# A change to a kernel

A Trainium2 kernel in Tile. Each change is traced through the code before it is run; then its result is given, and at the end why.

## The inputs

From the reference program:

~~~python
D_MODEL = 1024
BATCH = 1
SEQ = 512
DEPTH = 2
CHUNK = 64
Q_BLOCK = 128
N_MIXERS = 2
MEM_LEN = 256
MEM_WIDTH = D_MODEL // 4
MEM_HEADS = 4
MEM_HEAD_DIM = MEM_WIDTH // MEM_HEADS
TOKEN_WIDTH = D_MODEL - MEM_WIDTH
MIX_WIDTH = TOKEN_WIDTH + MEM_WIDTH
DIFF_HEAD_DIM = 64
DIFF_HEADS = TOKEN_WIDTH // (2 * DIFF_HEAD_DIM)
DIFF_PROJ = 3 * TOKEN_WIDTH + MEM_WIDTH
GLA_HEADS = 4
GLA_V_DIM = TOKEN_WIDTH // GLA_HEADS
GLA_K_DIM = GLA_V_DIM // 2
GLA_GATE_RANK = 16
GLA_GATE_TAU = 16.0
GLA_PROJ = 2 * GLA_HEADS * GLA_K_DIM + 2 * TOKEN_WIDTH + GLA_GATE_RANK + MEM_WIDTH
REL_BUCKETS = 32
REL_MAX_DIST = 128
D_FF = ((8 * D_MODEL // 3 + 127) // 128) * 128
CONV_WIDTH = 3
EPS = 1e-6
N_DIFF_LAYERS = (DEPTH + N_MIXERS - 1) // N_MIXERS
N_GLA_LAYERS = DEPTH // N_MIXERS
kernel_name = 'hybrid_diffattn_gla_memxattn_convffn'
_drawn_inputs = setup_inputs
def setup_inputs(seed: int = 0) -> dict:
    key = jax.random.key(seed)
    ks = jax.random.split(key, 21)
    f32 = jnp.float32
    def nrm(k, shape, scale):
        return jax.random.normal(k, shape, f32) * scale
    def gain(k, shape):
        return 1.0 + 0.05 * jax.random.normal(k, shape, f32)
    return {
        'x': nrm(ks[0], (BATCH, SEQ, D_MODEL), 1.0),
        'mem': nrm(ks[1], (BATCH, MEM_LEN, D_MODEL), 1.0),
        'rel_bias': nrm(ks[2], (REL_BUCKETS, DIFF_HEADS), 0.5),
        'attn_norm': gain(ks[3], (DEPTH, D_MODEL)),
        'ffn_norm': gain(ks[4], (DEPTH, D_MODEL)),
        'mem_norm': gain(ks[5], (DEPTH, D_MODEL)),
        'w_in_diff': nrm(ks[6], (N_DIFF_LAYERS, D_MODEL, DIFF_PROJ), D_MODEL ** -0.5),
        'diff_qk_norm': gain(ks[7], (N_DIFF_LAYERS, 2, DIFF_HEAD_DIM)),
        'diff_lambda': nrm(ks[8], (N_DIFF_LAYERS, 4, DIFF_HEAD_DIM), 0.1),
        'diff_out_norm': gain(ks[9], (N_DIFF_LAYERS, 2 * DIFF_HEAD_DIM)),
        'w_in_gla': nrm(ks[10], (N_GLA_LAYERS, D_MODEL, GLA_PROJ), D_MODEL ** -0.5),
        'gla_gate_w': nrm(ks[11], (N_GLA_LAYERS, GLA_GATE_RANK, GLA_HEADS * GLA_K_DIM), GLA_GATE_RANK ** -0.5),
        'gla_gate_b': nrm(ks[12], (N_GLA_LAYERS, GLA_HEADS * GLA_K_DIM), 0.1),
        'gla_out_norm': gain(ks[13], (N_GLA_LAYERS, GLA_V_DIM)),
        'w_mem_kv': nrm(ks[14], (DEPTH, D_MODEL, 2 * MEM_WIDTH), D_MODEL ** -0.5),
        'mem_qk_norm': gain(ks[15], (DEPTH, 2, MEM_HEAD_DIM)),
        'w_out': nrm(ks[16], (DEPTH, MIX_WIDTH, D_MODEL), MIX_WIDTH ** -0.5),
        'w_up': nrm(ks[17], (DEPTH, D_MODEL, 2 * D_FF), D_MODEL ** -0.5),
        'conv_w': nrm(ks[18], (DEPTH, CONV_WIDTH, 2 * D_FF), CONV_WIDTH ** -0.5),
        'conv_b': nrm(ks[19], (DEPTH, 2 * D_FF), 0.02),
        'w_down': nrm(ks[20], (DEPTH, D_FF, D_MODEL), D_FF ** -0.5),
    }
def setup_inputs(seed=0):
    import zlib
    import numpy as np
    out = dict(_drawn_inputs(seed))
    spreads = {}
    factors = {'mem_norm': 8.0,
     'gla_gate_b': 3.493,
     'gla_out_norm': 12.316,
     'mem_qk_norm': 8.0,
     'conv_b': 2.956}
    for name, (base, spread) in spreads.items():
        noise = np.random.default_rng([zlib.crc32(name.encode()), seed]).standard_normal(out[name].shape)
        drawn = base * np.exp(spread * noise) if base else spread * noise
        out[name] = __import__('jax').numpy.asarray(drawn.astype(out[name].dtype))
    for name, factor in factors.items():
        out[name] = (out[name] * factor).astype(out[name].dtype)
    return out
~~~

## The kernel

This version passes the check below. Parts that the changes do not touch are left out, as marked.

~~~python
import math
from bisect import bisect
from collections import deque
from contextlib import ExitStack
from itertools import cycle
import concourse.bass as bass
import concourse.tile as tile
from concourse import mybir
from concourse._compat import with_exitstack
F32 = mybir.dt.float32
F32R = mybir.dt.float32r
I32 = mybir.dt.int32
AF = mybir.ActivationFunctionType
ALU = mybir.AluOpType
AX = mybir.AxisListType
PSUM = bass.MemoryType.PSUM
DRAM = bass.MemoryType.DRAM
D = 1024
S = 512
KT = D // 128
NB = S // 128
MEM = 256
DFF = 2816
NJ = 2 * DFF // 128
EPS = 1e-6
LAM_INIT = 0.8 - 0.6 * math.exp(-0.3 * 0)
WTILE = 1024
HALVES = (6, 5)
XS = 36
WB = 6
TOGETHER = (((0, 2), (0, 0)), ((0, 3),), ((0, 1), (1, 1)), ((1, 2), (1, 0)), ((1, 3),))
NT = 3 * len(TOGETHER)
VNAMES = ('v0', 'v0', 'v2')
SCRIPT = """
# ... lines 35 to 41 left out
    L7 M8 3.5 T6 F0 3.64 b0
    V5 T7 8.42 V6 s1 N5 N4 F1
    L9 V7 P4 b2 4.45 T8 T9 s2 3.0
    L10 V8 3.55 X P5 q0
    L11 b3 V9 T10 4.2
    L12 F2 V10 s3 T11 3.8 q1 k0
    L13 3.15 l0 V11 T12 3.65
    L14 F3 t0 3.3 V12 T13 t1 l1 3.9 T14 l2 t2 2.3 O k1 t3 s4 l3 v0 t4 V13 V14 t6 t5 1.3 t7 F4 v1 s5 F5 6.15 ! 4.55
"""
ORDER = (('v', 0), ('qk', 1), ('kv', 0), ('qk', 2), ('vm', 2), ('kv', 1))
GLA = ("""
# ... lines 53 to 71 left out
PASS = ([[(0, (0, 1, 2)), (1, (0, 1, 2)), (2, (0, 1, 2)), (3, (0, 1, 2))],
# ... lines 73 to 75 left out
def _pieces():
    plan = []
    def piece(key, name, i, ks, *ranges):
        plan.append((key, name, i, ks, ranges))
    for l in range(2):
# ... lines 81 to 95 left out
        else:
            w = "w_in_gla"
            piece(("gm", 1), w, 0, K8, (2304, 2576))
            for c in range(5):
                piece(("g", c), w, 0, K8, (512 * c, min(512 * c + 512, 2304)))
        for i, part in enumerate(PASS[l]):
            for c, ks in part:
                piece(("o", l, i, c), "w_out", l, ks, (256 * c, 256 * c + 256))
        base = 0
        for nq in HALVES:
            for q in range(base, base + nq):
                piece(("ua", l, q), "w_up", l, K8, (256 * q, 256 * q + 256))
                piece(("ug", l, q), "w_up", l, K8, (DFF + 256 * q, DFF + 256 * q + 256))
            for c in range(4):
                piece(("dn", l, base, c), "w_down", l, tuple(range(2 * base, 2 * base + 2 * nq)),
                      (256 * c, 256 * c + 256))
            base += nq
    return plan
def _blocks():
    out = []
    for key, name, i, ks, ranges in _pieces():
        w = sum(b - a for a, b in ranges)
        step = WTILE // w
        out.append([(name, i, ks[j:j + step], ranges, w) for j in range(0, len(ks), step)])
    return out
class Filler:
    def __init__(self):
        self.q = deque()
        self.credit = 0.0
    def add(self, cost, fn):
        self.q.append((cost, fn))
    def mark(self, name):
        self.q.append((0.0, name))
    def _pop(self):
        cost, fn = self.q.popleft()
        if isinstance(fn, str):
            return fn
        fn()
        self.credit -= cost
        return None
    def fill(self, us):
        self.credit = min(self.credit, 0.0) + us
        while self.q and (self.credit > 0 or isinstance(self.q[0][1], str)):
            self._pop()
    def need(self, name):
        if any(fn == name for _, fn in self.q):
            credit = self.credit
            while self._pop() != name:
                pass
            self.credit = credit
    def flush(self):
        while self.q:
            self._pop()
        self.credit = 0.0
@with_exitstack
def trunk(ctx, tc, head_d, x_t, mem_t, wpack, cols_a_d, cols_d, conv_d, gate_d, rel_bias, diff_lambda, consts, onehot, out):
    nc = tc.nc
    mm = nc.tensor.matmul
    V, A, G = nc.vector, nc.scalar, nc.gpsimd
    perm = ctx.enter_context(tc.tile_pool(name="perm", bufs=1))
    xs = ctx.enter_context(tc.tile_pool(name="xs", bufs=1))
    wp = ctx.enter_context(tc.tile_pool(name="wp", bufs=2))
    cp = ctx.enter_context(tc.tile_pool(name="cp", bufs=4))
    ps = ctx.enter_context(tc.tile_pool(name="ps", bufs=2, space=PSUM))
    dr = ctx.enter_context(tc.tile_pool(name="dr", bufs=1, space=DRAM))
    ctx.enter_context(tc.manual_schedule(engines={mybir.EngineType.PE}))
    def bank(tag):
        return ps.tile([128, 512], F32, name=f"ps_{tag}", tag=tag)
    def xtile():
        return xs.tile([128, S], F32, name="xt", tag="xs", bufs=XS)
    def split_tiles(pool=None, tag="xs", bufs=XS):
        pool = pool or xs
        return (pool.tile([128, S], F32R, name=tag + "h", tag=tag, bufs=bufs),
                pool.tile([128, S], F32R, name=tag + "l", tag=tag, bufs=bufs))
    def small(name, bufs=None):
        return cp.tile([128, 16], F32, name=name, tag=name, bufs=bufs)
    def blk(b, w=128):
        return slice(w * b, w * b + w)
    C = perm.tile([128, 536], F32, name="C")[:, :512]
    ident = C[:, 0:128]
    MP, MF = C[:, 128:256].bitcast(I32), C[:, 256:384].bitcast(I32)
    eps = perm.tile([128, 1], F32, name="eps")
    V.memset(eps, EPS)
    def transpose(dst, src):
        n = src.shape[0]
        nc.tensor.transpose(dst, src, ident[:n, :n])
    def tables(name):
        tc.keep_in_program_order(A.preload_act_table_set(name))
    def newton(v, y, t):
        V.tensor_mul(t, y, y)
        V.scalar_tensor_tensor(t, t, -0.5, v, op0=ALU.mult, op1=ALU.mult)
        V.scalar_tensor_tensor(y, t, 1.5, y, op0=ALU.add, op1=ALU.mult)
# ... lines 188 to 190 left out
        V.tensor_scalar(v, src, inv, EPS, op0=ALU.mult, op1=ALU.add)
# ... lines 192 to 203 left out
    plan, blocks, made = _pieces(), _blocks(), []
    at = [0]
    def split_weights(c, raw, hi, lo, pin=False):
        ins = A.copy(hi[:, c], raw[:, c])
        if pin:
            tc.keep_in_program_order(ins)
        V.tensor_sub(lo[:, c], raw[:, c], hi[:, c].bitcast(F32))
    def raw_tile():
        return wp.tile([128, WTILE], F32, name="raw", tag="raw", bufs=3)
    def load_raw(raw, n):
        nc.sync.dma_start(raw[:, :n], wpack[at[0], :, :n])
        at[0] += 1
        return raw
    order = [(i, len(b[2]), b[4]) for i, piece in enumerate(blocks) for b in piece]
    first_of = [sum(len(q) for q in blocks[:i]) for i in range(len(blocks) + 1)]
    done, raw_q = [0], deque()
    def ahead():
        while len(raw_q) < 3 and done[0] + len(raw_q) < len(order):
            _, n, w = order[done[0] + len(raw_q)]
            raw_q.append(load_raw(raw_tile(), n * w))
    def make_block(raws=None):
        i, n, w = order[done[0]]
        if raws is None:
            ahead()
            raw = raw_q.popleft()
        else:
            raw = raws.pop(0)
        done[0] += 1
        while len(made) <= i:
            made.append([])
        hi, lo = (wp.tile([128, WTILE], F32R, name=t, tag=t, bufs=WB) for t in ("whi", "wlo"))
        split_weights(slice(0, n * w), raw, hi, lo, i == 2)
        made[i] += [(hi[:, blk(j, w)], lo[:, blk(j, w)]) for j in range(n)]
        if raws is None:
            ahead()
    used = [0]
    def weights(key, by_block=False):
        i = used[0]
        assert plan[i][0] == key, (plan[i][0], key)
        limit = first_of[i] + WB if by_block else first_of[min(i + 2, len(plan))]
        while done[0] < min(max(limit, first_of[i + 1]), len(order)):
            make_block()
        used[0] += 1
        parts, made[i] = made[i], None
        return parts
    def freed(i, k):
        if k in [sum(len(b[2]) for b in blocks[i][:j + 1]) - 1 for j in range(len(blocks[i]))] and done[0] < len(order):
            make_block()
    def split(hi, lo, src, gain):
        A.activation(hi, src, AF.Copy, scale=gain)
        V.scalar_tensor_tensor(lo, src, gain, hi.bitcast(F32), op0=ALU.mult, op1=ALU.subtract)
    F = Filler()
    def gemm(sh, sl, nb, key, w, evac, hook=None, late=False, spare=False):
        got, open_ = [], {}
        piece = [q[0] for q in plan].index(key)
        def unit(b, k0, k1):
            if not got:
                got.extend(weights(key, True))
            if k0 == 0:
                open_[b] = bank("tp" if spare and b == 0 else "lg" if late and b > 1 else "mm")[:, :w]
            p = open_[b]
            for k in range(k0, k1):
# ... lines 266 to 278 left out
        for b, k in units:
            F.add(6 * w / 2370.0, lambda b=b, k=k: unit(b, k, k + 2))
    def product(p, parts, n, pairs, ids=None):
        ids = range(len(parts)) if ids is None else ids
        first, last = (ids[0], ids[-1]) if len(ids) == len(parts) else (0, len(parts) - 1)
        for i in ids:
            (hi, lo), (bh, bl) = parts[i], pairs[i]
            mm(p, hi[:, blk(n)], bh, start=i == first, stop=False)
            mm(p, hi[:, blk(n)], bl, start=False, stop=False)
            mm(p, lo[:, blk(n)], bh, start=False, stop=i == last)
    xT = [None] * KT
    xh, xl = [None] * KT, [None] * KT
    xres = dr.tile([KT, 128, S], F32, name="xres")
    bias_d = dr.tile([6, 640], F32, name="bias_d")
    cols_a = perm.tile([128, 32], F32, name="cols_a")
    cols = perm.tile([128, 26], F32, name="cols")
    cv = [perm.tile([128, 4, NJ], F32, name=f"cv{l}") for l in range(2)]
    nlam = perm.tile([128, 1], F32, name="nlam")
    kmT = [None, perm.tile([128, 2, MEM], F32, name="kmT1")]
    vm = [None, perm.tile([128, 2, MEM], F32, name="vm1")]
    r_x = perm.tile([128, 3, 4], F32, name="r_x")
    r_mem = perm.tile([128, 2], F32, name="r_mem")
    def col(i, t=cols):
        return t[:, i:i + 1]
    c_attn = lambda l, k: col(8 * l + k, cols_a)
    c_mem = lambda l, k: col(16 + 8 * l + k, cols_a)
    c_ffn = lambda l, k: col(8 * l + k)
# ... lines 306 to 310 left out
    def group_norm(pool, y, nb, ng, d, on_dve=False, pin=False):
        ss = small("ss")
        for b in range(0, nb, 2):
            sq = xtile()[:, :2 * ng * d]
            A.activation(sq, y[:, b:b + 2].rearrange("p b n -> p (b n)"), AF.Square)
            ins = V.reduce_sum(ss[:, b * ng:(b + 2) * ng], sq.rearrange("p (g d) -> p g d", d=d), axis=AX.X)
            if pin and b == 0:
                tc.keep_in_program_order(ins)
        r = rsqrt(ss[:, :nb * ng], nb * ng, 1.0 / d, on_dve)
        yv = y.rearrange("p b (g d) -> p (b g) d", d=d)
        V.tensor_mul(yv, yv, r.unsqueeze(2).to_broadcast([128, nb * ng, d]))
    def bias_parts(rb, rs):
        V.tensor_copy(rs[:64, :6], rb)
        V.tensor_sub(rs[32:64, :6], rb[32:64], rs[32:64, :6].bitcast(F32))
    def bias_rows(rs, oh):
        out = []
        for tag, c in (("lg", slice(0, 512)), ("tp", slice(512, 640))):
            p = bank(tag)[:, :c.stop - c.start]
            mm(p, rs, oh[:, c], start=True, stop=True)
            out.append(p[:6])
        return out
    def lam(lv, lp):
        l2 = small("l2", 1)[:, :2]
        lv4 = lv.rearrange("p (a c b) -> p a c b", a=2, c=2)
        V.tensor_mul(lp, lv4[:, :, 0], lv4[:, :, 1])
        V.reduce_sum(l2, lp, axis=AX.X)
        A.activation(l2, l2, AF.Exp)
        V.scalar_tensor_tensor(nlam, l2[:, 1:2], -LAM_INIT, l2[:, 0:1], op0=ALU.add, op1=ALU.subtract)
    tables("natural_log_exp_and_others")
    memT = [xtile() for _ in range(4)]
    first = [bank("mm"), bank("mm"), bank("sm"), bank("sm")]
    def squares(src, acc):
        sq = xtile()
        A.activation(sq, src, AF.Square)
        if acc[0] is not None:
            V.tensor_add(sq, sq, acc[0])
        acc[0] = sq
    def token_rsqrt(tag, sq, nb, y, on_dve=False):
        p, ss = bank(tag), small("ss")[:, :nb]
        for b in range(nb):
            transpose(p[:, blk(b)], sq[:, blk(b)])
        V.reduce_sum(ss, p[:, :128 * nb].rearrange("p (b n) -> p b n", b=nb), axis=AX.X)
        return rsqrt(ss, nb, 1.0 / D, on_dve, y=y)
    def small_vectors():
        for c in (c_dq, c_mq(0), c_mq(1)):
            V.tensor_scalar_mul(c, c, 0.125)
        V.tensor_scalar_mul(c_do, c_do, 1.0 - LAM_INIT)
        for t in range(3):
            V.tensor_scalar_mul(c_go(t), c_go(t), 0.5)
        lam(lv, xtile()[:, 0:128].rearrange("p (a b) -> p a b", a=2))
    E = mybir.EngineType
    load = nc.sync.dma_start
    with tc.tile_pool(name="ini", bufs=1) as ip, tc.manual_schedule(engines={E.Activation, E.DVE, E.Pool, E.SP}):
        rb = ip.tile([64, 6], F32, name="rb")
        rs = ip.tile([128, 128], F32R, name="rs")
        oh_raw = ip.tile([64, 640], F32, name="oh_raw")
        oh = ip.tile([128, 640], F32R, name="oh")
# ... lines 368 to 374 left out
        raws = [ip.tile([128, WTILE], F32, name=f"raw{i}") for i in range(4)]
        for t in (blk(0, S // 2), blk(1, S // 2)):
            A.dma_start(raws[0][:, t], wpack[0, :, t])
        head = ip.tile([128, 32 + S], F32, name="head")
        for c in (slice(0, 32 + S // 2), slice(32 + S // 2, 32 + S)):
            load(head[:, c], head_d[:, c])
        xT[0] = head[:, 32:]
# ... lines 382 to 386 left out
        at[0] = 4
# ... lines 388 to 395 left out
        parts, acc, split_w = [], [None], [None]
        made.append(parts)
        done[0] = 4
        def operands(k):
            if k % 2 == 0:
                split_w[0] = [wp.tile([128, WTILE], F32R, name=n, tag=n, bufs=WB) for n in ("whi", "wlo")]
# ... lines 402 to 453 left out
    def mem_squares():
        for i in range(4):
            squares(memT[i], mem_acc)
        sq = mem_acc[0]
        V.tensor_add(sq[:, 0:256], sq[:, 0:256], sq[:, 256:512])
    def mem_kv(l):
        hs, ls = [None] * KT, [None] * KT
        km = [None]
        def operands(ks=range(KT)):
            if l == 0 and km[0] is None:
                mem_squares()
            if km[0] is None:
                km[0] = xtile().rearrange("p (b n) -> p b n", b=2)
            for k in ks:
                if k % 2 == 0:
                    mh, ml = split_tiles()
                c = blk(k % 2, 256)
                hs[k], ls[k] = mh[:, c], ml[:, c]
                split(hs[k], ls[k], memT[k // 2][:, c], c_mem(l, k))
        def ev(b, p):
            A.activation(km[0][:, b], p[:, :256], AF.Copy, scale=r_mem[:, b:b + 1])
            A.activation(vm[l][:, b], p[:, 256:], AF.Copy, scale=r_mem[:, b:b + 1])
        def keys(tag="lg"):
            F.need(f"kv{l}")
            p = bank(tag)
            for hp in range(2):
                for b in range(2):
                    transpose(p[:, 256 * hp + 128 * b:256 * hp + 128 * b + 128], km[0][:, b, blk(hp)])
            A.activation(kmT[l].rearrange("p a b -> p (a b)"), p, AF.Copy, scale=c_mk(l))
# ... lines 483 to 487 left out
    class MemAttn:
        def __init__(self, pool, l, qm, mix, on_dve):
            self.pool, self.l, self.qm, self.mix, self.on_dve = pool, l, qm, mix, on_dve
            self.live = {}
        def norm(self):
            group_norm(self.pool, self.qm, NB, 4, 64, self.on_dve, self.l == 1)
        def queries(self):
            self.qT = [xtile() for _ in range(2)]
            for hp in range(2):
                p = bank("tp")
                for b in range(NB):
                    transpose(p[:, blk(b)], self.qm[:, b, blk(hp)])
                A.activation(self.qT[hp], p, AF.Copy, scale=c_mq(self.l))
        def logits(self, *blocks):
            banks = [(bank(tag), bank(tag)) for _, tag in zip(blocks, ("lg", "sm") if self.l else ("lg", "tp"))]
            for b, pl in zip(blocks, banks):
                for hp in range(2):
                    for j in range(2):
                        hh = blk(j, 64)
                        mm(pl[j][:, blk(hp, 256)], self.qT[hp][hh, blk(b)], kmT[self.l][hh, hp], start=True, stop=True)
            for b, pl in zip(blocks, banks):
                self.softmax(b, pl)
        def softmax(self, b, pl):
            sm, rc = small("smm")[:, :4], small("rcm")[:, :4]
            for j in range(2):
# ... lines 513 to 522 left out
                self.live[2 * b + j] = pe
        def turn(self, u, tag="tp"):
            pe = self.live[u]
            pt = bank(tag)
            for t in range(4):
                transpose(pt[:, blk(t)], pe[:, blk(t)])
            pT = xtile()
            (V.tensor_copy if self.l or u % 2 == 0 else A.copy)(pT, pt)
            self.live[u] = pT
        def values(self, pair, tag="sm"):
            if pair == 0:
                self.out = [split_tiles() if self.l else split_tiles(self.pool, "mx", 4) for _ in range(2)]
# ... lines 535 to 547 left out
    def do(script, doing):
        for what in script.split():
            if what[0].isdigit():
                F.fill(float(what))
            else:
                doing[what[0]](int(what[1:] or 0))
    def diff_layer(pool, mix, acc):
        r = r_x[:, 0]
        qm = pool.tile([128, NB, MEM], F32, name="qm", bufs=1)
        kmT[0] = pool.tile([128, 2, MEM], F32, name="kmT0", bufs=1)
        vm[0] = pool.tile([128, 2, MEM], F32, name="vm0", bufs=1)
        vm1 = pool.tile([128, NB, 256], F32, name="v0", bufs=1)
        vv = pool.tile([128, NB, 512], F32, name="vv", bufs=1)
        vs = [vv[:, :, 0:256], vv[:, :, 256:512], vm1]
        qk = {}
        def halves(d0, d1):
            def ev(b, p):
                A.activation(d0[:, b], p[:, :256], AF.Copy, scale=r[:, b:b + 1])
                A.activation(d1[:, b], p[:, 256:], AF.Copy, scale=r[:, b:b + 1])
            return ev
        def project_qk(pr):
            qk[pr] = (pool.tile([128, NB, 256], F32, name="qs", bufs=1),
                      pool.tile([128, NB, 256], F32, name="ks", bufs=1))
            gemm(xh, xl, NB, ("qk", pr), 512, halves(*qk[pr]))
            F.mark(f"qk{pr}")
        heads, pairs, scales = {}, {}, {}
        def norms(pr, i):
            F.need(f"qk{pr}")
            group_norm(pool, qk[pr][i], NB, 4, 64)
        def prepare(h):
            pr, j = divmod(h, 2)
            t2 = []
            for src, g, nm in zip(qk[pr], (c_dq, c_dk), ("qT", "kT")):
                dst = pool.tile([128, S], F32, name=nm, bufs=3)
# ... lines 582 to 589 left out
        live = {}
        def members(t):
            pr, s = divmod(t, len(TOGETHER))
            out, at = [], 0
            for j, i in TOGETHER[s]:
                out.append((2 * pr + j, i, 4 * j + i, at))
                at += 128 * (i + 1)
            return pr, out, at
        def bias(h):
            bt = heads[h]["bt"] = pool.tile([128, S], F32, name="bt", bufs=2)
            src = bass.AP(tensor=bias_d.tensor, offset=bias_d[h].offset + 1, ap=[[1, 128], [1, 512]])
            nc.sync.dma_start(bt, src)
            G.memset(bt[0:64, 0:64], -1e30)
        def logits(t, tag="lg"):
            pr, group, _ = members(t)
            P = pairs[pr]
# ... lines 606 to 638 left out
        def turn(t):
            _, _, n = members(t)
            pt = bank("tp")
            for c in range(0, n, 128):
                transpose(pt[:, c:c + 128], live[t][:, c:c + 128])
            wT = xtile()
            A.copy(wT[:, :n], pt[:, :n])
            live[t] = wT
        def values(t):
            pr, group, _ = members(t)
            wT = live.pop(t)
            for h, i, _, at in group:
                H = heads[h]
# ... lines 652 to 660 left out
        def output(h, s0):
# ... lines 662 to 668 left out
            def scale():
                close()
                V.tensor_mul(rs, rs, y)
                o = heads[h]["o"] = pool.tile([128, NB, 128], F32, name="o", bufs=2)
                V.tensor_mul(o, po.rearrange("p (b d) -> p b d", d=128),
                                     rs.unsqueeze(2).to_broadcast([128, NB, 128]))
            scales[h] = scale
        def finish(h):
            p = bank("tp")
            for b in range(NB):
                transpose(p[:, blk(b)], heads[h]["o"][:, b])
            mh, ml = split_tiles()
            split(mh, ml, p, c_do)
            mix[h] = (mh, ml)
        qk[0] = (pool.tile([128, NB, 256], F32, name="qs", bufs=1),
                 pool.tile([128, NB, 256], F32, name="ks", bufs=1))
# ... lines 685 to 690 left out
        ops, keys = [None] * 2, [None] * 2
# ... lines 692 to 704 left out
        last = []
# ... lines 706 to 716 left out
    def gla_layer(pool, mix, acc):
        r = r_x[:, 2]
        qm = pool.tile([128, NB, MEM], F32, name="qm", bufs=1)
        q = pool.tile([128, NB, 384], F32, name="q", bufs=1)
        k = pool.tile([128, NB, 384], F32, name="k", bufs=1)
        v = pool.tile([128, NB, 768], F32, name="gv", bufs=1)
        rr = pool.tile([128, NB, 768], F32, name="rr", bufs=1)
# ... lines 724 to 728 left out
        def scales():
            token_rsqrt("sm", acc[0], NB, r_x[:, 2], True)
            V.tensor_scalar_mul(rq[:, :NB], r, 96.0 ** -0.5)
            V.tensor_scalar_mul(rh[:, :NB], r, 0.5)
        def copy(dst, src, b, sc=r):
            A.activation(dst, src, AF.Copy, scale=sc[:, b:b + 1])
        def ev_gl(b, p):
            copy(gl[:, b, :16], p[:, :16], b)
            copy(qm[:, b], p[:, 16:], b)
        def ev_r(b, p, off, w):
            th = xtile()[:, :w]
            d = rr[:, b, off:off + w]
            A.activation(th, p, AF.Tanh, scale=rh[:, b:b + 1])
            copy(d, p, b)
            V.scalar_tensor_tensor(d, th, 1.0, d, op0=ALU.add, op1=ALU.mult)
        def ev0(b, p):
            copy(q[:, b], p[:, :384], b, rq)
            copy(k[:, b, :128], p[:, 384:], b)
        def ev1(b, p):
            copy(k[:, b, 128:], p[:, :256], b)
            copy(v[:, b, :256], p[:, 256:], b)
# ... lines 750 to 763 left out
        gw = gate_raw[0]
        A.copy(gw3, gw)
        V.tensor_sub(gw3[64:96], gw[64:96], gw3[64:96].bitcast(F32))
        def turn_gate(i):
            p = bank("tp")
            for b in range(NB):
                transpose(p[:, blk(b)], gl[:, b])
            A.copy(gl3[0:16], p[:16])
            A.copy(gl3[64:80], p[:16])
            V.tensor_sub(gl3[32:48], p[:16], gl3[0:16].bitcast(F32))
# ... lines 774 to 777 left out
        def decay_sums(h):
            pz = bank(("lg", "sm")[h % 2])
            mm(pz[:96], gw3[:, blk(h, 96)], gl3, start=True, stop=True)
            t, la = xtile()[:96], xtile()[:96]
            A.activation(t, pz[:96], AF.Abs)
            A.activation(t, t, AF.Exp, scale=-1.0)
            A.activation(t, t, AF.Ln, bias=1.0)
            V.scalar_tensor_tensor(la, pz[:96], 0.0, t, op0=ALU.min, op1=ALU.subtract)
            sums[h] = pool.tile([96, S], F32, name=f"gs{h}", bufs=1)
            V.tensor_tensor_scan(sums[h], keep, la, 0.0, op0=ALU.mult, op1=ALU.add)
# ... lines 788 to 795 left out
        sv = s.rearrange("p (b n) -> p b n", b=NB)
# ... lines 797 to 811 left out
        def products(h):
# ... lines 813 to 819 left out
            x = qx[h] = pool.tile([96, NB, 192], F32, name="qx", bufs=2)
# ... lines 821 to 827 left out
        def scores(h):
            pp = bank("lg")
            for b in range(NB):
                mm(pp[:, blk(b)], ke[:, blk(b)], qi[:, blk(b)], start=True, stop=True)
            V.copy_predicated(sv, MF.unsqueeze(1).to_broadcast([128, NB, 128]),
                              pp.rearrange("p (b n) -> p b n", b=NB))
        def past_scores(h, b2):
            pp = bank("lg")
            for b in (2 * b2, 2 * b2 + 1):
                mm(pp[:, blk(b % 2, 192)], ki[:, blk(b)], qx[h][:, b], start=True, stop=True)
            pv = pp[:, :384].rearrange("p (b c n) -> p b c n", b=2, c=3)
            V.copy_predicated(
                sv[:, 2 * b2:2 * b2 + 2].rearrange("p b (c n) -> p b c n", c=2),
                MP.rearrange("p (c n) -> p c n", c=2).unsqueeze(1).to_broadcast([128, 2, 2, 64]), pv[:, :, 0:3:2])
            A.copy(sv[0:64, 2 * b2:2 * b2 + 2, 64:128], pv[0:64, :, 1])
        def turn_keys(h):
            pt = bank("tp")
            for b in range(3):
                transpose(pt[:, blk(b, 96)], ed[:, blk(b)])
            kd[h] = pool.tile([128, 3, 96], F32, name="kd", bufs=1)
            A.copy(kd[h].rearrange("p b d -> p (b d)"), pt[:, :288])
        state = {}
        def states(h, b2):
# ... lines 851 to 856 left out
            for b in bs:
                sl = p[:96, blk(b % 2, 192)]
                sn = pool.tile([96, 192], F32, name="st", bufs=4)
# ... lines 860 to 864 left out
        def outputs(h, b2):
            hv = blk(h, 192)
            if b2 == 0:
                o_[h] = pool.tile([128, NB, 192], F32, name="go", bufs=2)
            po = bank("sm")
            for b in (2 * b2, 2 * b2 + 1):
                oc = blk(b % 2, 192)
                mm(po[:, oc], s[:, blk(b)], v[:, b, hv], start=True, stop=b == 0)
                if b:
                    mm(po[:, oc], qx[h][:, b, 0:128], state[b - 1], start=False, stop=True)
            A.copy(o_[h][:, 2 * b2:2 * b2 + 2].rearrange("p b d -> p (b d)"), po[:, :384])
        rn = {}
        def norm(h):
            ss = small("ss")[:, :NB]
            for b in range(0, NB, 2):
                sq = xtile()[:, :384]
                A.activation(sq, o_[h][:, b:b + 2].rearrange("p b n -> p (b n)"), AF.Square)
                V.reduce_sum(ss[:, b:b + 2], sq.rearrange("p (g d) -> p g d", d=192), axis=AX.X)
            rn[h] = rsqrt(ss, NB, 1.0 / 192, True, y=small("rs0")[:, :NB])
        def gate(h):
            F.need(f"r{h // 2}")
            for b in range(NB):
                hv = rr[:, b, blk(h, 192)]
                V.scalar_tensor_tensor(hv, o_[h][:, b], rn[h][:, b:b + 1], hv, op0=ALU.mult, op1=ALU.mult)
        def finish(t):
            p = bank("tp")
            for b in range(NB):
                transpose(p[:, blk(b)], rr[:, b, blk(t)])
            mh, ml = split_tiles()
            split(mh, ml, p, c_go(t % 3))
            mix[t] = (mh, ml)
# ... lines 896 to 902 left out
    def load_x(src):
        for k in range(KT):
            xT[k] = xtile()
            nc.sync.dma_start(xT[k], src[k])
    def update(n, p, gain, acc):
        V.tensor_add(xT[n], xT[n], p)
        if gain is None:
            return
        xh[n], xl[n] = split_tiles()
        split(xh[n], xl[n], xT[n], gain(n))
        squares(xT[n], acc)
    def out_proj(l, mix, part, acc, late=None):
        got, kk = {}, dict(PASS[l][part])
        turns = cycle(("mm", "mm", "sm", "sm") if late is not None else ("mm", "sm") if acc else ("mm",))
        def unit(n, i):
            c, ks = n // 2, kk[n // 2]
            if i == 0:
                if c not in got:
                    got[c] = weights(("o", l, part, c))
                got["p", n] = bank(next(turns))
            p = got["p", n]
            product(p, got[c], n % 2, [mix[k] for k in ks], (i,))
            if i == len(ks) - 1:
                update(n, p, None if acc is None else (lambda k: c_ffn(l, k)), acc)
        def give(units):
            for u in units:
                F.add(0.65, lambda u=u: unit(*u))
        units = [(2 * c + n, i) for c, ks in PASS[l][part] for n in range(2) for i in range(len(ks))]
        if late is None:
            return give(units)
        early = [u for u in units if u[0] < 4 and kk[u[0] // 2][u[1]] != late]
        if l == 0:
            early.sort(key=lambda u: u[1] >= 2)
        give([u for u in early if u[0] < 3])
        return lambda: give([u for u in early if u[0] == 3] + [u for u in units if u not in early])
    gate_raw = [None]
    def ffn(pool, l, acc):
        rB = pool.tile([128, S], F32, name="rB", bufs=1)
        us = [pool.tile([128, S + 128], F32, name=f"u{i}", bufs=1)[:, :S + 2] for i in range(4)]
        for u in us:
            G.memset(u[:, 0:2], 0.0)
        nu = [0]
        def up(parts, n):
            i = nu[0]
            nu[0] += 1
            p = bank("mm" if i % 4 < 2 else "sm")
            product(p, parts, n, list(zip(xh, xl)))
            return p, us[i % 4]
        def conv(p, u, j):
            V.tensor_mul(u[:, 2:], p, rB)
            c = pool.tile([128, S], F32, name="cvo", bufs=6)
            A.activation(c, u[:, 2:], AF.Identity, scale=cv[l][:, 2, j:j + 1], bias=cv[l][:, 3, j:j + 1])
            V.scalar_tensor_tensor(c, u[:, 1:S + 1], cv[l][:, 1, j:j + 1], c, op0=ALU.mult, op1=ALU.add)
            V.scalar_tensor_tensor(c, u[:, 0:S], cv[l][:, 0, j:j + 1], c, op0=ALU.mult, op1=ALU.add)
            return c
        def row_scales(sq):
            p = bank("tp")
            (one, _), (hi, lo) = split_tiles(), split_tiles()
            G.memset(one[:, :128].bitcast(F32), 1.0)
            A.copy(hi, sq)
            V.tensor_sub(lo, sq, hi.bitcast(F32))
            mm(p, one[:, :128], hi, start=True, stop=False)
            mm(p, one[:, :128], lo, start=False, stop=True)
            v, t = xtile(), xtile()
            A.activation(rB, p, AF.Ln, scale=1.0 / D, bias=eps)
            V.tensor_scalar(v, p, 1.0 / D, EPS, op0=ALU.mult, op1=ALU.add)
            A.activation(rB, rB, AF.Exp, scale=-0.5)
            newton(v, rB, t)
        base = 0
        for half, nq in enumerate(HALVES):
            mids = []
            for q in range(base, base + nq):
                wa = weights(("ua", l, q))
                wg = None
                for n in range(2):
                    ua = up(wa, n)
                    wg = wg or weights(("ug", l, q))
                    ug = up(wg, n)
                    if q == 0 and n == 0:
                        row_scales(acc[0])
                    ca = conv(*ua, 2 * q + n)
                    cg = conv(*ug, 22 + 2 * q + n)
                    A.activation(cg, cg, AF.Silu)
                    V.tensor_mul(ca, ca, cg)
                    mh, ml = split_tiles() if len(mids) < 5 else split_tiles(pool, "mid", 18)
                    A.copy(mh, ca)
                    V.tensor_sub(ml, ca, mh.bitcast(F32))
                    mids.append((mh, ml))
            last = half == 1
            if last and l == 0:
                tables("natural_log_exp_and_others")
            acc2 = [None]
            for c in range(4):
                if last and l == 0 and c == 0:
                    gw = gate_raw[0] = pool.tile([128, S], F32, name="cvo", bufs=6)[:96, :384]
                    G.memset(gw, 0.0)
                    for b in range(3):
                        load(gw[32 * b:32 * b + 17], gate_d)
                pn = bank("lg"), bank("tp")
                parts = weights(("dn", l, base, c))
                final = last and l == 1 and c == 3
                for n in range(2):
                    cut = len(parts) - 2 if final and n else len(parts)
                    product(pn[n], parts[:cut], n, mids)
                for n in range(2):
                    if final and n == 1:
                        V.tensor_add(xT[7], xT[7], pn[n])
                        for t, tag, queue in ((blk(0, S // 2), "mm", nc.sync), (blk(1, S // 2), "sm", nc.scalar)):
                            p = bank(tag)[:, :S // 2]
                            product(p, parts[cut:], n, [(bh[:, t], bl[:, t]) for bh, bl in mids[cut:]])
                            V.tensor_add(xT[7][:, t], xT[7][:, t], p)
                            queue.dma_start(out[7, :, t], xT[7][:, t])
                        continue
                    update(2 * c + n, pn[n], (lambda k: c_attn(1, k)) if last and l == 0 else None, acc2)
                    if last and l == 0:
                        nc.sync.dma_start(xres[2 * c + n], xT[2 * c + n])
                    if last and l == 1:
                        nc.sync.dma_start(out[2 * c + n], xT[2 * c + n])
            base += nq
        return acc2
    acc = None
    for l in range(2):
        with tc.tile_pool(name=f"at{l}", bufs=2) as pool:
            mix = [None] * 8
            sums, acc = acc, [None]
            if l == 0:
                diff_layer(pool, mix, acc)
            else:
                gla_layer(pool, mix, sums)
                out_proj(1, mix, len(PASS[1]) - 1, acc)
                F.flush()
        with tc.tile_pool(name=f"ff{l}", bufs=2) as pool:
# ... lines 1035 to 1038 left out
    same = (i[:, None] // 64) == (i[None, :] // 64)
# ... lines 1040 to 1050 left out
def kernel(**inputs):
# ... lines 1052 to 1059 left out
    def wide(a, n):
        return a.reshape(n, 128).T
    blocks = [b for piece in _blocks() for b in piece]
# ... lines 1063 to 1068 left out
    two = lambda a: np.concatenate([a, a], axis=-1).reshape(-1, 128).T
# ... lines 1070 to 1087 left out
    for name, a in layouts.items():
        a = np.ascontiguousarray(a)
        arrays[f"in_{name}_dram"] = a
        args.append(nc.dram_tensor(f"in_{name}_dram", a.shape, mybir.dt.from_np(a.dtype),
                                   kind="ExternalInput").ap())
    args.append(nc.dram_tensor("out_0_dram", (KT, 128, S), F32, kind="ExternalOutput").ap())
# ... lines 1094 to 1098 left out
~~~

## The check

Each version is built for the chip and then run in the instruction-level simulator with its race detector on. The run must end, and the outputs must be finite and agree with the reference within bounds. A version can fail by a data race, a semaphore race, a deadlock, NaN or inf, wrong values, a read of memory that it has not written, or a refusal by the build. The simulator fills memory that was never written with NaN and refuses most reads of bytes that still belong to an earlier tile. Tile gives a tile its slot at its first write; tiles of one tag take their slots in the order in which the code first writes them, while other ready work may be reordered; a deadlock over slots is found when the kernel is built.

## Change 1, to the kernel above

~~~diff
--- before.py
+++ after.py
@@ -25,7 +25,7 @@
 EPS = 1e-6
 LAM_INIT = 0.8 - 0.6 * math.exp(-0.3 * 0)
 WTILE = 1024
-HALVES = (6, 5)
+HALVES = (4, 4, 3)
 XS = 36
 WB = 6
 TOGETHER = (((0, 2), (0, 0)), ((0, 3),), ((0, 1), (1, 1)), ((1, 2), (1, 0)), ((1, 3),))
@@ -118,6 +118,7 @@
         step = WTILE // w
         out.append([(name, i, ks[j:j + step], ranges, w) for j in range(0, len(ks), step)])
     return out
+TURNS = ('mm', 'mm', 'sm', 'sm', 'lg', 'lg', 'tp', 'tp')
 class Filler:
     def __init__(self):
         self.q = deque()
@@ -221,6 +222,32 @@
         while len(raw_q) < 3 and done[0] + len(raw_q) < len(order):
             _, n, w = order[done[0] + len(raw_q)]
             raw_q.append(load_raw(raw_tile(), n * w))
+    def combined(raw, n):
+        pairs = n // 2
+        full = lambda t: t[:, :512 * pairs].rearrange("p (j i c) -> p j i c", j=pairs, i=4)
+        (h0, l0), (h1, l1) = [tuple(wp.tile([128, WTILE], F32R, name=t, tag=t, bufs=WB) for t in ("whi", "wlo"))
+                              for _ in range(2)]
+        r, sums_ = full(raw), sum_pool[0].tile([128, WTILE], F32, name="wsum", bufs=2)
+        a12, a22, a11, a21 = (r[:, :, i] for i in range(4))
+        sv = sums_[:, :512 * pairs].rearrange("p (i j c) -> p i j c", i=4, j=pairs)
+        s1, s2, s3, s4 = (sv[:, i] for i in range(4))
+        ADD.tensor_add(s1, a21, a22)
+        ADD.tensor_sub(s3, a11, a21)
+        ADD.tensor_sub(s2, s1, a11)
+        ADD.tensor_sub(s4, a12, s2)
+        A.copy(full(h0)[:, :, :3], r[:, :, :3])
+        V.tensor_sub(full(l0)[:, :, :3], r[:, :, :3], full(h0)[:, :, :3].bitcast(F32))
+        m = slice(0, 512 * pairs)
+        A.copy(h1[:, m], sums_[:, m])
+        V.tensor_sub(l1[:, m], sums_[:, m], h1[:, m].bitcast(F32))
+        out = []
+        for j in range(pairs):
+            own = lambda t, i: t[:, 512 * j + 128 * i:512 * j + 128 * i + 128]
+            new = lambda t, i: t[:, 128 * (pairs * i + j):128 * (pairs * i + j) + 128]
+            out.append([(own(h0, 2), own(l0, 2)), (own(h0, 0), own(l0, 0)), (new(h1, 3), new(l1, 3)),
+                        (own(h0, 1), own(l0, 1)), (new(h1, 0), new(l1, 0)), (new(h1, 1), new(l1, 1)),
+                        (new(h1, 2), new(l1, 2))])
+        return out
     def make_block(raws=None):
         i, n, w = order[done[0]]
         if raws is None:
@@ -231,16 +258,22 @@
         done[0] += 1
         while len(made) <= i:
             made.append([])
-        hi, lo = (wp.tile([128, WTILE], F32R, name=t, tag=t, bufs=WB) for t in ("whi", "wlo"))
-        split_weights(slice(0, n * w), raw, hi, lo, i == 2)
-        made[i] += [(hi[:, blk(j, w)], lo[:, blk(j, w)]) for j in range(n)]
+        if plan[i][0][0] == "dn":
+            made[i] += combined(raw, n)
+        else:
+            hi, lo = (wp.tile([128, WTILE], F32R, name=t, tag=t, bufs=WB) for t in ("whi", "wlo"))
+            split_weights(slice(0, n * w), raw, hi, lo, i == 2)
+            made[i] += [(hi[:, blk(j, w)], lo[:, blk(j, w)]) for j in range(n)]
         if raws is None:
             ahead()
-    used = [0]
+    used, sum_pool = [0], [None]
+    ADD = G
     def weights(key, by_block=False):
         i = used[0]
         assert plan[i][0] == key, (plan[i][0], key)
         limit = first_of[i] + WB if by_block else first_of[min(i + 2, len(plan))]
+        if i + 1 < len(plan) and plan[i + 1][0][0] == "dn":
+            limit = first_of[i + 1] + 1
         while done[0] < min(max(limit, first_of[i + 1]), len(order)):
             make_block()
         used[0] += 1
@@ -938,22 +971,26 @@
     gate_raw = [None]
     def ffn(pool, l, acc):
         rB = pool.tile([128, S], F32, name="rB", bufs=1)
-        us = [pool.tile([128, S + 128], F32, name=f"u{i}", bufs=1)[:, :S + 2] for i in range(4)]
-        for u in us:
-            G.memset(u[:, 0:2], 0.0)
-        nu = [0]
-        def up(parts, n):
+        sum_pool[0] = pool
+        old = list(zip(xh, xl))
+        nu, taken = [0], [0]
+        def ctile():
+            return pool.tile([128, S], F32, name="cvo", bufs=8)
+        def up(parts, n, ops):
             i = nu[0]
             nu[0] += 1
-            p = bank("mm" if i % 4 < 2 else "sm")
-            product(p, parts, n, list(zip(xh, xl)))
-            return p, us[i % 4]
-        def conv(p, u, j):
-            V.tensor_mul(u[:, 2:], p, rB)
-            c = pool.tile([128, S], F32, name="cvo", bufs=6)
-            A.activation(c, u[:, 2:], AF.Identity, scale=cv[l][:, 2, j:j + 1], bias=cv[l][:, 3, j:j + 1])
-            V.scalar_tensor_tensor(c, u[:, 1:S + 1], cv[l][:, 1, j:j + 1], c, op0=ALU.mult, op1=ALU.add)
-            V.scalar_tensor_tensor(c, u[:, 0:S], cv[l][:, 0, j:j + 1], c, op0=ALU.mult, op1=ALU.add)
+            p = bank(TURNS[i % 8])
+            product(p, parts, n, ops)
+            return p
+        def conv(p, j, scaled):
+            if not scaled:
+                u = ctile()
+                V.tensor_mul(u, p, rB)
+                p = u
+            c = ctile()
+            A.activation(c, p, AF.Identity, scale=cv[l][:, 2, j:j + 1], bias=cv[l][:, 3, j:j + 1])
+            V.scalar_tensor_tensor(c[:, 1:], p[:, :S - 1], cv[l][:, 1, j:j + 1], c[:, 1:], op0=ALU.mult, op1=ALU.add)
+            V.scalar_tensor_tensor(c[:, 2:], p[:, :S - 2], cv[l][:, 0, j:j + 1], c[:, 2:], op0=ALU.mult, op1=ALU.add)
             return c
         def row_scales(sq):
             p = bank("tp")
@@ -968,56 +1005,156 @@
             V.tensor_scalar(v, p, 1.0 / D, EPS, op0=ALU.mult, op1=ALU.add)
             A.activation(rB, rB, AF.Exp, scale=-0.5)
             newton(v, rB, t)
-        base = 0
-        for half, nq in enumerate(HALVES):
+        def scaled_tokens():
+            out = []
+            for k in range(KT):
+                t = ctile()
+                V.scalar_tensor_tensor(t, xT[k], c_ffn(l, k), rB, op0=ALU.mult, op1=ALU.mult)
+                hi, lo = split_tiles()
+                A.copy(hi, t)
+                V.tensor_sub(lo, t, hi.bitcast(F32))
+                out.append((hi, lo))
+            return out
+        def mid_tile():
+            taken[0] += 1
+            pool_, tag, bufs = (pool, "mid", 18) if taken[0] <= 18 else (xs, "xs", XS)
+            return pool_.tile([128, S], F32R, name="mid", tag=tag, bufs=bufs)
+        def parts_of(t, hi, lo):
+            A.copy(hi, t)
+            V.tensor_sub(lo, t, hi.bitcast(F32))
+        left, right = blk(0, 256), blk(1, 256)
+        def combine(b2, b1):
+            t12, t34 = ctile(), ctile()
+            ADD.tensor_sub(t12[:, left], b1[:, right], b1[:, left])
+            ADD.tensor_sub(t12[:, right], b2[:, right], t12[:, left])
+            ADD.tensor_sub(t34[:, left], b2[:, right], b1[:, right])
+            ADD.tensor_sub(t34[:, right], b2[:, left], t12[:, right])
+            h, lo, m = (mid_tile(), mid_tile()), (mid_tile(), mid_tile()), mid_tile()
+            parts_of(b1[:, left], m[:, left], m[:, right])
+            for t, hi, lw in zip((t12, t34), h, lo):
+                parts_of(t, hi, lw)
+            two = lambda hi, lw, c: (hi[:, c], lw[:, c])
+            return lambda bh, bl: [
+                (m[:, left], m[:, right]), two(bh, bl, left), two(bh, bl, right), two(h[1], lo[1], right),
+                two(h[0], lo[0], left), two(h[0], lo[0], right), two(h[1], lo[1], left)]
+        def down(base, nq, mids, tags, last, acc2):
+            first = used[0]
+            sizes = [2 if plan[i][0][0] == "dn" else 1 for i, _, _ in order]
+            live = sum(sizes[first_of[first]:done[0]])
+            emitted = [0] * 4
+            banks = {}
+            two = 2 if nq == 4 else 1
+            seq = [(0, m) for m in range(nq - 1)] + [(1, m) for m in range(two)] + [(0, nq - 1)]
+            seq += [(1, m) for m in range(two, nq)] + [(c, m) for c in (2, 3) for m in range(nq)]
+            def refill():
+                nonlocal live
+                while done[0] < len(order) and live + sizes[done[0]] <= WB and done[0] < first_of[min(used[0] + 2, len(plan))]:
+                    live += sizes[done[0]]
+                    make_block()
+            def start(c):
+                assert plan[used[0]][0] == ("dn", l, base, c)
+                used[0] += 1
+                ta, tb = tags if c % 2 else tags[::-1]
+                banks[c] = [bank(t) for t in (ta, ta, tb, tb)]
+            def region(c, i):
+                b, h = ((2, left), (0, left), (0, right), (1, left), (1, right), (2, right), (3, left))[i]
+                return banks[c][b], h, b
+            def multiply(c, m, i, seen, end):
+                p, h, b = region(c, i)
+                (hi, lo), (bh, bl) = made[first + c][m][i], mids[m][i]
+                for s_, (w, v) in enumerate(((hi, bh), (hi, bl), (lo, bh))):
+                    mm(p[:, h], w, v, start=b not in seen, stop=end and s_ == 2)
+                    seen.add(b)
+            def decode(c):
+                n1, n2, b = 2 * c, 2 * c + 1, banks[c]
+                u = ctile()
+                x1, x2 = xT[n1], xT[n2]
+                A.copy(u[:, left], b[2][:, left])
+                V.tensor_add(x1[:, left], x1[:, left], b[2][:, left])
+                V.tensor_add(u[:, left], u[:, left], b[2][:, right])
+                V.tensor_add(u[:, right], u[:, left], b[1][:, right])
+                V.tensor_add(u[:, left], u[:, left], b[3][:, left])
+                V.tensor_add(x1[:, right], x1[:, right], u[:, right])
+                x2v = x2.rearrange("p (h c) -> p h c", h=2)
+                V.tensor_add(x2v, x2v, u[:, left].unsqueeze(1).to_broadcast([128, 2, 256]))
+                return x1, x2, b
+            def finish_tile(n):
+                if last and l == 0:
+                    xh[n], xl[n] = split_tiles()
+                    split(xh[n], xl[n], xT[n], c_attn(1, n))
+                    squares(xT[n], acc2)
+                    nc.sync.dma_start(xres[n], xT[n])
+                if last and l == 1:
+                    nc.sync.dma_start(out[n], xT[n])
+            seen = [set() for _ in range(4)]
+            refill()
+            for c, m in seq:
+                if c not in banks:
+                    start(c)
+                    refill()
+                piece = first + c
+                size = len(blocks[piece][m // 2][2]) // 2
+                if last and l == 1 and c == 3:
+                    if m == 0:
+                        for i in (0, 5, 4, 6, 3, 1, 2):
+                            for mm_ in range(nq):
+                                multiply(c, mm_, i, seen[c], mm_ == nq - 1)
+                else:
+                    for i in (0, 5, 4, 6, 3, 1, 2):
+                        multiply(c, m, i, seen[c], m == nq - 1)
+                if m == nq - 1:
+                    made[piece] = None
+                if m == 2 * (m // 2) + size - 1:
+                    live -= 2
+                    refill()
+                if m < nq - 1:
+                    continue
+                x1, x2, b = decode(c)
+                V.tensor_add(x2, x2, b[1])
+                finish_tile(2 * c + 1)
+                if last and l == 1 and c == 3:
+                    for h, queue in ((left, nc.sync), (right, nc.scalar)):
+                        V.tensor_add(x1[:, h], x1[:, h], b[0][:, h])
+                        queue.dma_start(out[2 * c, :, h], x1[:, h])
+                else:
+                    V.tensor_add(x1, x1, b[0])
+                    finish_tile(2 * c)
+        base, tokens, acc2 = 0, old, None
+        for part, nq in enumerate(HALVES):
             mids = []
+            taken[0] = 0
+            nu[0] = 0
             for q in range(base, base + nq):
+                if q == 2:
+                    tokens = fresh
                 wa = weights(("ua", l, q))
-                wg = None
+                wg, c2 = None, []
                 for n in range(2):
-                    ua = up(wa, n)
+                    ua = up(wa, n, tokens)
                     wg = wg or weights(("ug", l, q))
-                    ug = up(wg, n)
+                    ug = up(wg, n, tokens)
                     if q == 0 and n == 0:
                         row_scales(acc[0])
-                    ca = conv(*ua, 2 * q + n)
-                    cg = conv(*ug, 22 + 2 * q + n)
+                    ca = conv(ua, 2 * q + n, q > 1)
+                    cg = conv(ug, 22 + 2 * q + n, q > 1)
                     A.activation(cg, cg, AF.Silu)
                     V.tensor_mul(ca, ca, cg)
-                    mh, ml = split_tiles() if len(mids) < 5 else split_tiles(pool, "mid", 18)
-                    A.copy(mh, ca)
-                    V.tensor_sub(ml, ca, mh.bitcast(F32))
-                    mids.append((mh, ml))
-            last = half == 1
+                    c2.append(ca)
+                    if n == 0:
+                        bh, bl = mid_tile(), mid_tile()
+                        parts_of(ca, bh, bl)
+                mids.append(combine(*c2)(bh, bl))
+                if q == 0:
+                    fresh = scaled_tokens()
+            last = part == len(HALVES) - 1
+            acc2 = [None]
             if last and l == 0:
                 tables("natural_log_exp_and_others")
-            acc2 = [None]
-            for c in range(4):
-                if last and l == 0 and c == 0:
-                    gw = gate_raw[0] = pool.tile([128, S], F32, name="cvo", bufs=6)[:96, :384]
-                    G.memset(gw, 0.0)
-                    for b in range(3):
-                        load(gw[32 * b:32 * b + 17], gate_d)
-                pn = bank("lg"), bank("tp")
-                parts = weights(("dn", l, base, c))
-                final = last and l == 1 and c == 3
-                for n in range(2):
-                    cut = len(parts) - 2 if final and n else len(parts)
-                    product(pn[n], parts[:cut], n, mids)
-                for n in range(2):
-                    if final and n == 1:
-                        V.tensor_add(xT[7], xT[7], pn[n])
-                        for t, tag, queue in ((blk(0, S // 2), "mm", nc.sync), (blk(1, S // 2), "sm", nc.scalar)):
-                            p = bank(tag)[:, :S // 2]
-                            product(p, parts[cut:], n, [(bh[:, t], bl[:, t]) for bh, bl in mids[cut:]])
-                            V.tensor_add(xT[7][:, t], xT[7][:, t], p)
-                            queue.dma_start(out[7, :, t], xT[7][:, t])
-                        continue
-                    update(2 * c + n, pn[n], (lambda k: c_attn(1, k)) if last and l == 0 else None, acc2)
-                    if last and l == 0:
-                        nc.sync.dma_start(xres[2 * c + n], xT[2 * c + n])
-                    if last and l == 1:
-                        nc.sync.dma_start(out[2 * c + n], xT[2 * c + n])
+                gw = gate_raw[0] = ctile()[:96, :384]
+                G.memset(gw, 0.0)
+                for b in range(3):
+                    load(gw[32 * b:32 * b + 17], gate_d)
+            down(base, nq, mids, (("mm", "sm"), ("lg", "tp"))[nu[0] // 4 % 2], last, acc2)
             base += nq
         return acc2
     acc = None
~~~

### Trace

1. The diff, in order.
 - `HALVES = (4, 4, 3)`: `_pieces` now gives `dn` pieces of 8, 8 and 6 k-tiles.
 - `TURNS`: the bank tags of eight consecutive up products.
 - `combined`: splits a `dn` raw block into seven stationary operands per k pair; takes two `whi`, two `wlo` and one `wsum`.
 - `make_block` and `weights`: branch to `combined`; make only one `dn` block ahead.
 - `ffn`: `us` goes, `cvo` becomes 8, `up` walks `TURNS`, `conv` shifts its output slices.
 - `scaled_tokens`, `mid_tile`, `combine`: new activations, seven `mid` tiles per q.
 - `down`: seven products per pair into four banks per column piece, an interleaved `seq`, then `decode`.
 - The part loop calls `down(..., (("mm", "sm"), ("lg", "tp"))[nu[0] // 4 % 2], ...)`.

2. Is the algebra right? In `a12, a22, a11, a21` the 128-column blocks are (k0,n0), (k0,n1), (k1,n0), (k1,n1), so k1 is inner index 1. `combine(*c2)` receives b2 = n 0 and b1 = n 1, which agrees. T1 = B12-B11, T2 = B22-T1, T3 = B22-B12, T4 = B21-T2; S1 = A21+A22, S3 = A11-A21, S2 = S1-A11, S4 = A12-S2. Lists pair A11·B11, A12·B21, S4·B22, A22·T4, S1·T1, S2·T2, S3·T3. `decode` and the adds of `b[1]` and `b[0]` after it form x1 left P1+P2, x1 right P1+P6+P5+P3, x2 left P1+P6+P7+P4, x2 right P1+P6+P7+P5. These are Winograd's four outputs, so the algebra closes.

3. Are all operand bytes written? `full(h0)[:, :, :3]` leaves block 3 unwritten, but `own` is called only with 2, 0 and 1. `new` uses `128 * (pairs * i + j)`, the layout of `sv`, and the slice `m` covers all of it for pairs = 2 and pairs = 1. In `m`, hi sits left and lo right, as the first list entry reads it. In `conv`, c is fully written by the activation before the shifted adds; the absent terms are the former zero columns. Closed.

4. Accumulation flags. The order (0,5,4,6,3,1,2) opens bank 2 left, then bank 2 right without start, and so on. The Trainium skill (PSUM) states that the first matmul's flag clears the bits of the whole 2 KiB bank and leaves data, so the right half then overwrites where its bits are clear and later passes add. `start=b not in seen` gives exactly one start per bank. Closed.

5. Do weight slots run out? A `dn` block counts 2 of WB = 6. At the last `ug`, live slots are ua 2 + ug 2 + one `dn` block 2 = 6. In `down` with nq 4, `refill` reaches three blocks: c0b0, c0b1, c1b0. After (0,1) `live -= 2` allows c1b1; after (1,1) c2b0. (1,2) finds c1b1 made. With nq 3 the blocks hold 2 and 1 pairs, and the release test fires at m = 1 and m = 2. For the final c = 3 both blocks exist before m = 0: c3b0 after (1,2), c3b1 after (2,1). No shortage here.

6. `xs` slots: xT 8 + old halves 16 + fresh 16 = 40 against 36. The last fresh pairs wait for the old halves, read last by q = 1. Those ups use lg, lg, tp, tp, banks that do not need q 1's own evacuation, so the tensor engine can finish q 1 and free them. With 28 mids, 10 spill to `xs`: 8 + 16 + 10 = 34. This one holds.

7. Space and legality. The ff pool goes from 2048 + 10240 + 12288 + 36864 = 61440 bytes to 2048 + 16384 + 36864 + 8192 = 63488. With xs 73728, raw 12288, whi and wlo 49152, and about 7944 of printed `perm`, that is 206600, against about 208 KiB. The `cp` tags that keep the pool's `bufs=4` cost 256 bytes each, and about 6 KB remains; unseen tiles are in left-out lines, so the exact total is not formed. GpSimd operands are raw, `wsum` and `cvo`, all SBUF. Every VectorE instruction in `decode` and `conv` has one PSUM input. Nothing refused is visible.

8. Now the banks of `down`. `ps` has `bufs=2`, with four tags: two banks per tag, eight in all. First call: nq = 4, so `nu[0]` = 16, and 16 // 4 % 2 = 0. The index selects one inner pair: tags = ("mm", "sm"). `ta, tb = tags if c % 2 else tags[::-1]`:
 - c = 0: ta "sm", tb "mm"; banks sm, sm, mm, mm.
 - c = 1: ta "mm", tb "sm"; banks mm, mm, sm, sm.
 Both column pieces need all four banks of the same two tags. The swap changes only their order; lg and tp are never used in this call.

9. Do c = 0 and c = 1 overlap? `seq` for nq 4 begins (0,0), (0,1), (0,2), (1,0), (1,1), (0,3). At (0,0) all seven regions are multiplied, so c 0 gets slots for its four banks. At (1,0) the first product is i = 0, region (2, left), which is c 1's bank 2, tag "sm". Both sm slots hold c 0's banks 0 and 1. Those are read by `decode(0)`, `V.tensor_add(x2, x2, b[1])` and `V.tensor_add(x1, x1, b[0])`, all issued after (0,3), and `multiply(0, 3, ...)` still writes both.

10. Can reordering rescue it? `tc.manual_schedule(engines={mybir.EngineType.PE})` holds the tensor engine to written order; (1,0) stands before (0,3). So (1,0) waits for a release of c 0's banks, that release needs (0,3), and (0,3) is queued behind (1,0). No other engine can free the slot, since it belongs to an unfinished accumulation. The cycle is independent of timing.

11. Do the other calls differ? The third part has nq = 3, `nu[0]` = 12, and 12 // 4 % 2 = 1, giving ("lg", "tp"): `seq` is (0,0), (0,1), (1,0), (0,2), with the same conflict. Every call has it, and layer 0's first is met first.

12. Weighing: algebra, weight slots and activation slots close. The certain fault is the slot cycle at (1,0) of the first `down`, where eight banks would be needed and the chosen pair of tags owns four. The forecast is a deadlock found when the kernel is built. The remaining doubt is how strictly `manual_schedule` pins the order, and the unseen space.

Verdict before the run: it deadlocks (chance of passing: 5 in 100).

### Result

The version deadlocked.

~~~text
DeadlockException: Deadlock detected!
Tile whi_3563 (needed by I-3572, InstTensorCopy from kernel.py::238) is waiting for a slot of tag 'whi' (without tag= or offset=, a tile's tag is its name) of pool 'wp' (bufs=6); all of that tag's slots are held by whi_3405, whi_3407, whi_3420, whi_3422, whi_3481, whi_3483.
Tile ps_sm_3519 (needed by I-3521, InstMatmult from kernel.py::1066) is waiting for a slot of tag 'sm' of pool 'ps' (bufs=2); all of that tag's slots are held by ps_sm_3435, ps_sm_3436.
Tile raw_3576 (needed by I-3577, InstDMACopy from kernel.py::215) is waiting for a slot of tag 'raw' (without tag= or offset=, a tile's tag is its name) of pool 'wp' (bufs=3); all of that tag's slots are held by raw_3418, raw_3433, raw_3494.
Tile wsum_3670 (needed by I-3671, InstTensorTensor from kernel.py::234) is waiting for a slot of tag 'wsum' (without tag= or offset=, a tile's tag is its name) of pool 'ff0' (bufs=2); all of that tag's slots are held by wsum_3567, wsum_3603.
If the tiles on a line above must be live at the same time, raise bufs= for their tag or give some of them another tag.
  line 1231, in kernel: with _tile.TileContext(nc) as tc:
~~~

## Trying a fix

Steps 8 to 10 found it: I-3521, the first product of (1,0), needs ps_sm_3519, while c = 0 holds ps_sm_3435 and ps_sm_3436. The repair is to give odd pieces the other two tags; the other three tags' waits follow behind that one.

~~~diff
--- before.py
+++ after.py
@@ -1055,5 +1055,5 @@
                 assert plan[used[0]][0] == ("dn", l, base, c)
                 used[0] += 1
-                ta, tb = tags if c % 2 else tags[::-1]
+                ta, tb = tags[c % 2]
                 banks[c] = [bank(t) for t in (ta, ta, tb, tb)]
             def region(c, i):
@@ -1155,5 +1155,5 @@
                 for b in range(3):
                     load(gw[32 * b:32 * b + 17], gate_d)
-            down(base, nq, mids, (("mm", "sm"), ("lg", "tp"))[nu[0] // 4 % 2], last, acc2)
+            down(base, nq, mids, (("mm", "sm"), ("lg", "tp"))[::(-1) ** (nu[0] // 4)], last, acc2)
             base += nq
         return acc2
~~~

With nu[0] = 16, c = 0 takes mm and sm and c = 1 takes lg and tp; with 12 the order is reversed. All eight banks then serve two open pieces, and c = 2 starts after (0,3), so decode(0) can release its banks. The patch adds no tile. The first deadlock may still have hidden a fault in SBUF space, in the activation slots or in rounding; the counts recounted from the code close, so passing is likelier than not. Chance of passing: 77 in 100.

The patched version stopped with an error in the simulator.

~~~text
RuntimeError: I-3581: start=False matmul into ps_sm_3437 outside an open accumulation group in that PSUM bank (none started, already stopped, or the data belongs to another group): missing start=True?
~~~

### A second try, on top of the first

The deadlock is gone, and a fault that it hid now shows. The message says that I-3581 adds into ps_sm_3437, bank 2 of c = 0, with no group open. `region` puts products 0 and 5 in the two halves of bank 2, 4 and 3 in bank 1, and 1 and 2 in bank 0. `multiply` starts once per bank, but `stop=end and s_ == 2` stops once per half. At (0,3) product 0 ends with stop on I-3580; the first matmul of product 5, I-3581, follows with start=False. Banks 1 and 0 would fail alike. The stop belongs on the last product of each bank in the order (0, 5, 4, 6, 3, 1, 2): 5, 6, 3 and 2. A second start would instead clear the bits of both halves.

~~~diff
--- before.py
+++ after.py
@@ -1064,5 +1064,5 @@
                 (hi, lo), (bh, bl) = made[first + c][m][i], mids[m][i]
                 for s_, (w, v) in enumerate(((hi, bh), (hi, bl), (lo, bh))):
-                    mm(p[:, h], w, v, start=b not in seen, stop=end and s_ == 2)
+                    mm(p[:, h], w, v, start=b not in seen, stop=end and s_ == 2 and i in (2, 3, 5, 6))
                     seen.add(b)
             def decode(c):
~~~

Every bank now has one start and one stop, the stop on its last matmul. That also holds where the last piece runs each product over all pairs, since the product order is the same. `decode` comes after all of them. The patch changes no tile and no count. What remains is what the simulator has not reached: the decoded values, their rounding against the bounds, and races. The algebra closes, so passing is likely. Chance of passing: 84 in 100.

The patched version passed the check.

The passing run confirms both patches together; the patched version was not run on a chip. The tag patch cures the deadlock and keeps the interleaved `seq`. The stop patch cures the fault for the check only: products, starts and order are unchanged, and on trn2 the stop flag has no effect. It gives up no overlap and no part of the change. No other printed place needs mending.

## Why change 1 failed

A tile that must wait for a slot of its tag can wait only for accesses that its own instruction does not hold back. That rule rests on the check's text and the deadlock message. Before the change, `pn = bank("lg"), bank("tp")` was filled and read for one column piece before the next, so no read that frees a bank stood behind the next piece's products.

The runs showed a second rule: in the simulator a matmul with `start=False`, issued as in this kernel, needs a group still open in its bank, as the message puts it, so here two halves of a bank that accumulate in turns under one start take one stop, on the bank's last matmul. Outputs that are finished one after another may each have their own start and stop, as in `outputs` of `gla_layer`. The Trainium skill (PSUM) says that `last_mm` behaves as flag 0x0 on trn2, so the early stop would not have changed the sums there. Before the change, each bank of `ffn` held a single output, which its last matmul stopped once.

On a chip. The build stops while the instructions are being ordered, so no program exists and nothing reaches a chip.

The trace in hindsight. The forecast was right and by the right cause. Steps 8 to 10 decided it, and they hold.

Step 4 checked the starts and wrote "Closed", but did not check the stops. The `stop` argument closed a bank after its first half in the last pair, which the simulator refused once the deadlock was gone. On a chip the step's conclusion about the sums stands.

Step 7 is false in "Every VectorE instruction in `decode` and `conv` has one PSUM input": `V.tensor_add(x1[:, right], x1[:, right], u[:, right])` has none, nor do `conv`'s adds when `scaled` is false. The true count is at most one, which is what legality needs.

The other numbers recount correctly: 28 mids with 10 spilled, 63488 and 206600 bytes. Step 7 left its space total open because of left-out lines. The two patches add no tile, and the patched version passed, so the space suffices.

To carry over. When a change interleaves two accumulation groups on an engine held to written order, list the PSUM tags each group takes and check that both groups' banks fit the slots of those tags until the first group's readers can run. Where several outputs in one bank and on the same 32-partition quadrants accumulate in turns, check the stop as well as the start: one of each, on the bank's last and first matmul.
